# Two-layer normalized block with pooling, index-selected attention and gated mixing

A Trainium2 kernel in Tile, and a series of changes to it. Each change is traced through the code, then its result is given.

The kernel runs two layers over 528 tokens: 16 meta tokens and 512 inputs. Each layer normalizes the rows into `hhi` and `hlo`, projects them with weights split into F32R high and low parts, and combines a pooling branch, attention over selected keys and gates formed by a seven-product block multiplication in `mix_gates`. TensorE and VectorE keep the order in which the code is written (`tc.manual_schedule`), while ScalarE, GpSimd and the DMAs are ordered by data and by slots. Python generators in `fill` and `sel` and the delayed calls in `pend` are interleaved with the matmul groups by `half_done` and `group_done`. Tiles share slots by tag: six for `L`, one each for `R`, `Ahi`, `Alo`, `C` and `D`, and eight PSUM banks split over `d`, `a` and `v`.

## The inputs

The reference program's inputs, by name, type and shape:

~~~text
x: float32 [1, 512, 1024]
meta_tokens: float32 [16, 1024]
norm_gain: float32 [2, 1024]
w_in: float32 [2, 1024, 4808]
q_norm_gain: float32 [2, 64]
k_norm_gain: float32 [2, 64]
pool_w: float32 [2, 4, 128, 128]
pool_b: float32 [2, 512]
pool_scale: float32 [2, 512]
w_branch_a: float32 [2, 512, 1024]
w_branch_b: float32 [2, 512, 1024]
w_out: float32 [2, 1024, 1024]
~~~

## The kernel

This version passes the check below. Parts that the changes do not touch are left out, as marked.

~~~python
from collections import deque
from contextlib import ExitStack, nullcontext
import concourse.bass as bass
import concourse.tile as tile
from concourse import mybir
from concourse._compat import with_exitstack
F32 = mybir.dt.float32
F32R = mybir.dt.float32r
AF = mybir.ActivationFunctionType
OP = mybir.AluOpType
AX = mybir.AxisListType
D = 1024
KT = D // 128
T = 528
NM = 16
NH = 8
HD = 64
EPS = 1e-6
BIG = 1e30
TAKEN = -3e38
IDX_SCALE = (NH ** -0.5) * (HD ** -0.5)
TOK = [(0, 16), (16, 128), (144, 128), (272, 128), (400, 128)]
HB = 272
NCOL = 968
LB = 6
R_ATT = (1.4, 1.1)
FULL = 0.88
CAP = 1.5
W0 = 3
LAG0 = 2
# ... lines 31 to 33 left out
FI = 6
QN = 2
R_IDX = 3
UF = 2
QI = 3
LEAD = 5
NK = [144, 272, 400, 528]
KPARTS = [[(0, 144)], [(0, 272)], [(0, 400)], [(0, 272), (272, 256)]]
KV = 200
class Metered:
    def __init__(self, engine, cost):
        self.engine, self.cost, self.us = engine, cost, 0.0
    def __getattr__(self, name):
        fn = getattr(self.engine, name)
        def call(*a, **k):
            self.us += self.cost(name, *a)
            return fn(*a, **k)
        return call
def cols(ap):
    n = 1
    for d in ap.shape[1:]:
        n *= d
    return n
def pe_cost(name, out, a, b):
    if name == "transpose":
        return 0.056 if a.dtype == F32R else 0.107
    n = cols(b)
    if a.dtype == F32R:
        return n / 2400
    return 4 * n / 2400 / (2 if out.shape[0] <= 64 else 1)
def dve_cost(name, out, a=None, *rest):
    if name == "memset":
        return 0.1
    n = max(cols(out), cols(a))
    return 0.1 + n * (0.00052 if name in ("tensor_copy", "tensor_scalar") else 0.00104)
@with_exitstack
def tile_block(ctx: ExitStack, tc: tile.TileContext, x, meta, w_in, pool_w, w_a, w_b, w_out, rows, hgain, c_tab, out):
    nc = tc.nc
    act, gp = nc.scalar, nc.gpsimd
    pe, dve = Metered(nc.tensor, pe_cost), Metered(nc.vector, dve_cost)
    one = ctx.enter_context(tc.tile_pool(name="one", bufs=1))
    wpool = ctx.enter_context(tc.tile_pool(name="wpool", bufs=2))
    tmp = ctx.enter_context(tc.tile_pool(name="tmp", bufs=2))
    psum = ctx.enter_context(tc.tile_pool(name="psum", bufs=4, space=bass.MemoryType.PSUM))
    ctx.enter_context(tc.manual_schedule(engines={mybir.EngineType.PE, mybir.EngineType.DVE}))
    def f(ap):
        return ap.bitcast(F32)
    BANKS = {"d": 3, "a": 4, "v": 1}
    def bank(tag, dt=F32):
        return psum.tile([128, 512], dt, tag=tag, name=tag, bufs=BANKS[tag])
    def w_rows(w, c0, cols):
        return w.rearrange("(k p) e -> p k e", p=128)[:, :, c0:c0 + cols]
    chunks = []
    mixed = set()
    for l in range(2):
        wi = w_rows(w_in[l], 0, w_in.shape[2])
        chunks.append([(wi[:, :, 512:640], 0), (wi[:, :, 2688:2816], 128)])
        mb = [3784, 4040, 4296, 4552]
        order = [2176, 2432, 1664, 1920, 1408, 1152, 0, 640, 896, 256]
        chunks += [[(wi[:, :, c:c + 256], 0)] for c in order]
        chunks += [[(w_rows(w_b[l], c, 512), 0)] for c in (0, 512)]
        mixed |= set(range(len(chunks), len(chunks) + 8))
        chunks += [[(wi[:, :, c:c + 256], 0)] for c in (*mb, 2760, 3016, 3272, 3528)]
        chunks += [[(w_rows(w_a[l], c, 512), 0)] for c in (0, 512)]
        chunks += [[(w_rows(w_out[l], c, 256), 0)] for c in (0, 256, 512, 768)]
    W = {"load": 0, "prep": 0, "use": 0}
    raws, ready = {}, {}
    def w_load():
        c = W["load"]
        if c >= len(chunks):
            return
        W["load"] += 1
        kt = chunks[c][0][0].shape[1]
        cols = 2048 // kt
        raws[c] = []
        for s in range(2):
            r = wpool.tile([128, kt // 2, cols], F32, tag="raw", name="raw", bufs=3)
            for src, o in chunks[c]:
                nc.sync.dma_start(r[:, :, o:o + src.shape[2]], src[:, s * kt // 2:(s + 1) * kt // 2, :])
            raws[c].append(r)
# ... lines 114 to 117 left out
    def prep_one():
        popped[0] += 1
        prep_q.popleft()()
    def w_tile():
        return wpool.tile([128, 1024], F32R, tag="w", name="w", bufs=8)
    def w_prep_enqueue(eng=dve):
# ... lines 124 to 133 left out
        parts = ready[c] = ([], [])
        def split(which):
            t = w_tile().rearrange("p (k e) -> p k e", e=cols)
            parts[which].extend(t[:, k] for k in range(kt // 2))
            return t
        his = {}
        def high(s):
            his[s] = split(0)
            act.copy(his[s], raws[c][s])
        def low(s):
            eng.tensor_sub(split(1), raws[c][s], f(his[s]))
            if s == 1:
                del raws[c]
                w_load()
        def second():
            low(0)
            high(1)
        prep_q.extend((lambda: high(0), second, lambda: low(1)))
    def mixed_prep(c):
        r0, r1 = raws[c]
        blk = {"a11": r0[:, :, 0:128], "a21": r0[:, :, 128:256], "a12": r1[:, :, 0:128], "a22": r1[:, :, 128:256]}
        src = {"a11": "a11", "a12": "a12", "a22": "a22", "s3": "a11", "s2": "a11", "s1": "a21", "s4": "a12"}
        ops = ready[c]
        def hi(n):
            t = w_tile().rearrange("p (s k e) -> p s k e", s=2, k=4)
            ops[n] = t
            act.copy(t[:, 0], blk[src[n]])
        def lo(n):
            dve.tensor_sub(ops[n][:, 1], blk[src[n]], f(ops[n][:, 0]))
        def mix(eng, n, x, y, op):
            eng.tensor_tensor(blk[src[n]], blk[src[x]], blk[src[y]], op=op)
        def i0():
            hi("a11")
        def i1():
            lo("a11")
            mix(gp, "s3", "a11", "a21b", OP.subtract)
        def i2():
            hi("s3")
            hi("a12")
            mix(gp, "s1", "a21b", "a22", OP.add)
        def i3():
            lo("s3")
            lo("a12")
            mix(dve, "s2", "a22", "s3", OP.subtract)
            hi("s1")
        def i4():
            lo("s1")
            hi("s2")
        def i5():
            lo("s2")
            mix(dve, "s4", "a12", "s2", OP.subtract)
            hi("a22")
        def i6():
            lo("a22")
            hi("s4")
        def i7():
            lo("s4")
            del raws[c]
            w_load()
        def counted(fn):
            def item():
                fn()
                progress[c] += 1
            return item
        src["a21b"] = "a21"
        progress[c] = 0
        return [counted(fn) for fn in (i0, i1, i2, i3, i4, i5, i6, i7)]
    def flush_prep():
        while prep_q:
            prep_one()
    def chunk(ahead=True):
        flush_prep()
        c = W["use"]
        W["use"] += 1
        if ahead:
            w_prep_enqueue()
        return ready.pop(c)
    pend = deque()
    fill = deque()
    count = [0]
    rate = [1]
    def later(fn, n=2):
        pend.append((count[0] + n, fn))
    def pump(n=1):
        for _ in range(n):
            while fill:
                try:
                    next(fill[0])
                    break
                except StopIteration:
                    fill.popleft()
# ... lines 225 to 227 left out
    def half_done():
        credit[0] += rate[0] / 2
        n = int(credit[0])
        credit[0] -= n
        pump(n)
    def group_done():
        count[0] += 1
        due = [p for p in pend if p[0] <= count[0]]
        for p in due:
            pend.remove(p)
        for p in due:
            p[1]()
        if prep_q and hold[0]:
            hold[0] -= 1
            prep_one()
        half_done()
        spare[0] += FULL * (pe.us - seen[0]) - (dve.us - seen[1])
        spare[0] = min(spare[0], CAP)
        seen[0], seen[1] = pe.us, dve.us
        while spare[0] > 0 and sel:
            before = dve.us
            try:
                next(sel[0])
            except StopIteration:
                sel.popleft()
            spare[0] -= dve.us - before
        seen[1] = dve.us
    def flush():
        while pend:
            pend.popleft()[1]()
    def drain():
        while fill:
            pump()
    warm = one.tile([128, 1], F32, name="warm")
    ones = one.tile([128, 1], F32, name="ones")
    dve.memset(ones, 1.0)
    act.activation(warm, ones, AF.Exp)
    idle = tmp.tile([128, 544], F32R, tag="L", name="idle", bufs=LB)
    gp.memset(f(idle), 0.0)
    gp.tensor_copy(idle[:, :512], f(idle[:, :512]))
    def spin(n):
        ps = bank("d")
        for _ in range(n):
            pe.matmul(ps[:, :512], idle[:, :128], idle[:, :512], start=True, stop=True)
    spin(W0)
    consts = one.tile([128, NCOL], F32, name="consts")
    par = one.tile([32, 128], F32, name="par")
    gains = one.tile([128, 2, 2, 64], F32, name="gains")
    xt = one.tile([128, 4, D], F32, tag="C", name="xt")
    mt = one.tile([16, D], F32, tag="Alo", name="mt")
    dma = nc.sync.dma_start
    dma(consts[:, :128], c_tab[:, :128])
    dma(mt, meta)
    dma(par, rows)
    dma(xt[:, 0, :], x[0, 0:128, :])
    dma(xt[:, 1, :], x[0, 128:256, :])
    w_load()
    for t in range(2, 4):
        dma(xt[:, t, :], x[0, t * 128:(t + 1) * 128, :])
    dma(consts[:, 128:], c_tab[:, 128:])
    dma(gains, bass.AP(tensor=hgain.tensor, offset=hgain.offset, ap=[[0, 128], [128, 2], [64, 2], [1, 64]]))
    w_load()
    ident = consts[:, 0:128]
    rect = consts[:, 128:192].rearrange("p (g c) -> p g c", g=4)
# ... lines 292 to 295 left out
    identr = one.tile([128, 128], F32R, name="identr")
    act.copy(identr, ident)
    mhalf = one.tile([128, 1], F32, name="mhalf")
    dve.memset(mhalf, -0.5)
    parT = one.tile([128, 32], F32, name="parT")
    psc = one.tile([128, 8], F32, name="psc")
    RES = [one.tile([128, KT, T], F32, tag="R", name="res")]
    dram = ctx.enter_context(tc.tile_pool(name="dram", bufs=1, space=bass.MemoryType.DRAM))
    KK = one.tile([128, 2, T], F32R, name="KK")
    KI = {}
    V = one.tile([128, 4, 64], F32, name="V")
    VM = one.tile([16, 64], F32, name="VM")
    wab = one.tile([128, 4, NH], F32, name="wab")
    wsg = one.tile([128, 4, NH], F32, name="wsg")
    Cq = one.tile([128, 5, 64], F32, name="Cq")
    Sq = one.tile([128, 5, 64], F32, name="Sq")
    Ck = one.tile([128, 5, 64], F32, name="Ck")
    Sk = one.tile([128, 5, 64], F32, name="Sk")
    BV = one.tile([128, 4, 2, 64], F32, name="BV")
    def small(n, name):
        return tmp.tile([128, n], F32, tag=f"sm{n}", name=name, bufs=6)
    def sheet(n, name):
        if n > HB:
            return tmp.tile([128, 544], F32, tag="L", name=name, bufs=LB)
        return tmp.tile([128, HB], F32, tag="tt", name=name, bufs=6)
    def tables(l):
        gk = tmp.tile([128, 64], F32, tag="gk", name="gk", bufs=1)
        gp.tensor_scalar(gk, gains[:, 1, l], -0.125, None, op0=OP.mult)
        gq = gains[:, 0, l]
        def bc(g):
            return g[:, None, :].to_broadcast([128, 5, 64])
        def sw(g):
            return g.rearrange("p (a d) -> p a d", a=2)[:, None, ::-1, :].to_broadcast([128, 5, 2, 32])
        s4 = stab.rearrange("p t (a d) -> p t a d", a=2)
        for tab, g, w in ((Ck, gk, Sk), (Cq, gq, Sq)):
            gp.tensor_tensor(tab, ctab, bc(g), op=OP.mult)
            gp.tensor_tensor(w.rearrange("p t (a d) -> p t a d", a=2), s4, sw(g), op=OP.mult)
    def inv_rms(o, i):
        if i is not None:
            gp.tensor_scalar(o, i, EPS, None, op0=OP.add)
        gp.tensor_tensor(o, o, mhalf[:o.shape[0], :1].to_broadcast(list(o.shape)), op=OP.pow)
    hhi = one.tile([128, KT, T], F32R, name="hhi")
    hlo = one.tile([128, KT, T], F32R, name="hlo")
    H = hhi, hlo
    def norm_half(l, hf, rstd, lag=1, pool=(1, 3, 5, 7)):
        a, n = (0, HB) if hf == 0 else (HB, T - HB)
        rb = bank("a")
        for t in ((0, 1, 2) if hf == 0 else (3, 4)):
            s, m = TOK[t]
            pe.transpose(rb[:, s - a:s - a + m], rstd[:m, t:t + 1].to_broadcast([m, 128]), ident[:m, :m])
        ts_ = {}
        for k in range(KT + lag):
            if k < KT:
                t = ts_[k] = tmp.tile([128, 544], F32, tag="L", name="t", bufs=LB)
                dve.scalar_tensor_tensor(t[:, :n], RES[0][:, k, a:a + n], parT[:, l * 8 + k:l * 8 + k + 1], rb[:, :n],
                                         op0=OP.mult, op1=OP.mult)
                end = act.copy(hhi[:, k, a:a + n], t[:, :n])
            if k >= lag:
                j = k - lag
                t = ts_.pop(j)
                (gp if j in pool else dve).tensor_sub(hlo[:, j, a:a + n], t[:, :n], f(hhi[:, j, a:a + n]))
        return end.ins
    def tok_group(t, w, e=256):
        s, m = TOK[t]
        ps = bank("d")
        for h in H:
            for k in range(KT):
                pe.matmul(ps[:m, :e], h[:, k, s:s + m], w[0][k][:, :e], start=k == 0 and h is hhi, stop=False)
                if h is hlo and k == 3:
                    half_done()
        for k in range(KT):
            pe.matmul(ps[:m, :e], hhi[:, k, s:s + m], w[1][k][:, :e], start=False, stop=k == KT - 1)
        return ps
    def tok_trio(w, mid):
        hi, lo = H
        pss = [bank("v"), bank("d"), bank("d")]
        first, last_ = range(KT // 2), range(KT // 2, KT)
        for a, b, ks in ((hi, w[0], first), (lo, w[0], first), (hi, w[0], last_), (lo, w[0], last_),
                         (hi, w[1], range(KT))):
# ... lines 375 to 381 left out
        return pss
    def dense(w, mt_, a, n, rhs=H, kt=KT, late=False):
        ps = bank("d")
        c = slice(mt_ * 128, (mt_ + 1) * 128)
        steps = [(w[0], r, k) for k in range(kt) for r in rhs] + [(w[1], rhs[0], k) for k in range(kt)]
        if late:
            steps.sort(key=lambda e: e[1] is rhs[1])
        parts = max(n * kt // 1024, 1)
        for e, (ww, r, k) in enumerate(steps):
            pe.matmul(ps[:, :n], ww[k][:, c], r[:, k, a:a + n], start=e == 0, stop=e == len(steps) - 1)
            if (e + 1) % (len(steps) // parts) == 0 and e + 1 < len(steps):
                (group_done if (e + 1) * 4 // len(steps) == 2 and parts == 4 else half_done)()
        return ps
    def swapped(ap, h):
        return ap.rearrange("p (h a d) -> p h a d", h=h, a=2)[:, :, ::-1, :]
    def kv_post(l, t, ps):
        s, m = TOK[t]
        p2 = ps[:m, :256].rearrange("p (g c) -> p g c", g=2)[:, :, 0:64]
        sq = tmp.tile([128, 64], F32, tag="tt", name="sq", bufs=6)
# ... lines 401 to 404 left out
        t1 = tmp.tile([128, HB], F32, tag="tt", name="t1", bufs=6)
        t2 = tmp.tile([128, HB], F32, tag="tt", name="t2", bufs=6)
# ... lines 407 to 418 left out
            def meta_values():
                rp = bank("a")
                pe.matmul(rp[:, :64], repl, VM, start=True, stop=True)
                for h in range(NH):
                    dve.tensor_scalar(BV[:, h // 2, h % 2, :], rp[:, :64], hmask[:, h:h + 1], None, op0=OP.mult)
            later(meta_values, 3)
        gp.tensor_tensor(t1[:m, :128], t1[:m, :128], t2[:m, :128], op=OP.add)
        ks = tmp.tile([128, 4, 128], F32R, tag="P", name="ks", bufs=3)
        k4 = ks[:m].rearrange("p (g a) (b d) -> p g a b d", g=2, b=2)
        b1 = v1[:, :, None, :].to_broadcast([m, 2, 2, 64])
        def second():
            dve.tensor_scalar(t1[:m, :64], t1[:m, :64], rk[:m], None, op0=OP.mult)
            act.copy(k4[:, :, 0], b1)
        def third():
            dve.tensor_sub(k4[:, :, 1], b1, f(k4[:, :, 0]))
        def trans():
            tp = bank("a", F32R)
            for j in range(4):
                pe.transpose(tp[:, j * 128:j * 128 + m], ks[:m, j, :], identr[:m, :m])
            t4 = f(tp).rearrange("p (g j c) -> p g j c", g=2, j=2)
            act.copy(KK[:, :, s:s + m], t4[:, 0, :, :m])
            act.copy(KI[0][:, :, s:s + m], t4[:, 1, :, :m])
# ... lines 441 to 443 left out
    def q_post(t, ps, normed, dst):
        s, m = TOK[t]
        p3 = ps[:m, :256].rearrange("p (h d) -> p h d", h=4)
        t1 = tmp.tile([128, HB], F32, tag="tt", name="t1", bufs=6)
        t2 = tmp.tile([128, HB], F32, tag="tt", name="t2", bufs=6)
        v1 = t1[:m, :256].rearrange("p (h d) -> p h d", h=4)
        C, S = (Cq[:m, t], Sq[:m, t]) if normed else (ctab[:m, t], stab[:m, t])
        dve.tensor_tensor(v1, p3, C[:, None, :].to_broadcast([m, 4, 64]), op=OP.mult)
        dve.tensor_tensor(t2[:m, :256].rearrange("p (h a d) -> p h a d", h=4, a=2), swapped(ps[:m, :256], 4),
                          S.rearrange("p (a d) -> p a d", a=2)[:, None, :, :].to_broadcast([m, 4, 2, 32]), op=OP.mult)
        if normed:
            sq = tmp.tile([128, HB], F32, tag="tt", name="sq", bufs=6)
            act.activation(sq[:m, :256], ps[:m, :256], AF.Square, scale=HD ** -0.5)
            ss = small(4, "ss4")
            dve.tensor_reduce(ss[:m], sq[:m, :256].rearrange("p (h d) -> p h d", h=4), axis=AX.X, op=OP.add)
            rq = small(4, "rq")
            inv_rms(rq[:m], ss[:m])
        gp.tensor_tensor(t1[:m, :256], t1[:m, :256], t2[:m, :256], op=OP.add)
        if normed:
            qs = tmp.tile([128, 544], F32R, tag="L", name="qs", bufs=LB)[:, :512].rearrange("p (h c) -> p h c", h=4)
        else:
            qs = tmp.tile([128, 4, 128], F32R, tag="P", name="qs", bufs=3)
        def second():
            if normed:
                dve.tensor_tensor(v1, v1, rq[:m, :, None].to_broadcast([m, 4, 64]), op=OP.mult)
            act.copy(qs[:m, :, 0:64], v1)
        def third():
            dve.tensor_sub(qs[:m, :, 64:128], v1, f(qs[:m, :, 0:64]))
        def trans():
            tp = bank("a", F32R)
            for h in range(4):
                pe.transpose(tp[:, h * 128:h * 128 + m], qs[:m, h, :], identr[:m, :m])
            act.copy(dst, f(tp).rearrange("p (h c) -> p h c", h=4)[:, :, :m])
        later(second, 1)
        later(third, QN if normed else QI)
        later(trans, QN + 1 if normed else QI + 1)
    SC = {}
    def index_steps(i, g, qS):
        n = NK[i]
        for hh in range(4):
            h = 4 * g + hh
            r = tmp.tile([128, 544], F32, tag="L", name="r", bufs=LB)
# ... lines 486 to 494 left out
    def accumulate(i, h, r):
        n = NK[i]
        if h == 0:
            SC[i] = tmp.tile([128, n], F32, tag=f"sc{i}", name=f"sc{i}", bufs=1)
# ... lines 499 to 524 left out
    QS = {}
    SIL = {}
    split_q = []
    def attention(ensure):
        st, pvs, pms = {}, {}, {}
        def logits(u):
            i, j = divmod(u, 4)
            if j == 0:
                ensure(i)
                pms[i] = tmp.tile([128, NH, 16], F32, tag="pm", name="pm")
            st[u] = []
            for hh in range(2):
                h = 2 * j + hh
                qS = QS[i, h // 4][:, h % 4, :]
                for pi, (o, w) in enumerate(KPARTS[i]):
                    ps = bank("a")
                    pe.matmul(ps[:, :w], qS, KK[:, 0, o:o + w], start=True, stop=False)
                    pe.matmul(ps[:, :w], qS, KK[:, 1, o:o + w], start=False, stop=True)
                    st[u].append((hh, pi, o, w, ps))
        def soft(u):
            i, j = divmod(u, 4)
            n = NK[i]
            mn, sm = small(2, "mn"), small(2, "sm")
            L = {}
            for hh, pi, o, w, ps in st[u]:
                if pi == 0:
                    L[hh] = tmp.tile([128, 544], F32, tag="L", name="lt", bufs=LB)
                e = min(w, n - o)
                dve.tensor_tensor_reduce(L[hh][:, o:o + e], ps[:, :e], SC[i][:, n - 1::-1] if i == 0 else SC[i][:, o:o + e], 1.0,
                                         3e38 if pi == 0 else mn[:, hh:hh + 1], op0=OP.add, op1=OP.min,
                                         accum_out=mn[:, hh:hh + 1])
            for hh in range(2):
                act.activation(L[hh][:, :n], L[hh][:, :n], AF.Exp, scale=-1.0, bias=mn[:, hh:hh + 1],
                               accum_out=sm[:, hh:hh + 1])
            st[u] = L, sm
        def scale(u):
            i, j = divmod(u, 4)
            n = NK[i]
            L, sm = st[u]
            rs = small(2, "rs")
            dve.reciprocal(rs, sm)
            for hh in range(2):
                act.activation(L[hh][:, 16:n], L[hh][:, 16:n], AF.Copy, scale=rs[:, hh:hh + 1])
                dve.tensor_scalar(pms[i][:, 2 * j + hh, :], L[hh][:, 0:16], rs[:, hh:hh + 1], None, op0=OP.mult)
            st[u] = L
        def turn(u):
            i = u // 4
            L = st[u]
            pts = []
            for b0 in range(1, i + 2, 2):
# ... lines 575 to 580 left out
                pt = tmp.tile([128, 4, 128], F32, tag="P", name="pt", bufs=3)
# ... lines 582 to 584 left out
        def values(u):
            i, j = divmod(u, 4)
            if j == 0:
                pvs[i] = bank("v")
            for bs, pt in st.pop(u):
                for x_, b in enumerate(bs):
                    for p in range(2):
                        pe.matmul(pvs[i][64 * p:64 * p + 64, j * 128:(j + 1) * 128], V[:, b - 1, :],
                                  pt[:, 2 * x_ + p, :], start=j == 0 and b == 1, stop=False, skip_group_check=True)
        def meta_turn(i):
            tp = bank("a")
            pe.transpose(tp[:, :128], pms[i].rearrange("p h c -> p (h c)"), ident)
            pt = tmp.tile([128, 128], F32, tag="ptm", name="ptm", bufs=1)
            act.copy(pt, tp[:, :128])
            pms[i] = pt
        def meta_values(i):
            for j in range(4):
                pe.matmul(pvs[i][:, j * 128:(j + 1) * 128], BV[:, j].rearrange("p a d -> p (a d)"), pms[i],
                          start=False, stop=True, skip_group_check=True)
        def gated(i):
            s = TOK[i + 1][0]
            dst = SIL["a"][:, :, s:s + 128]
            dve.tensor_tensor(dst, pvs[i].rearrange("p (a c) -> p a c", a=4), dst, op=OP.mult)
            split_q.append((s, 128))
        for u in range(-1, 17):
            if u + 1 < 16:
                logits(u + 1)
            if 0 <= u < 16:
                scale(u)
            if u >= 1:
                values(u - 1)
                if u % 4 == 0:
                    meta_values(u // 4 - 1)
            yield
            if u + 1 < 16:
                soft(u + 1)
            if u >= 1 and u % 4 == 0:
                gated(u // 4 - 1)
            if 0 <= u < 16:
                turn(u)
                if u % 4 == 3:
                    meta_turn(u // 4)
            yield
    def meta_attn(qm):
        ps = bank("a")
        q = qm.rearrange("p h c -> p (h c)")
        pe.matmul(ps[:, :16], q, KK[:, 0, 0:16], start=True, stop=False)
        pe.matmul(ps[:, :16], q, KK[:, 1, 0:16], start=False, stop=True)
        yield
        mn, sm = small(1, "mmn"), small(1, "msm")
        lt = tmp.tile([128, 544], F32, tag="L", name="lt", bufs=LB)
# ... lines 636 to 644 left out
        pt = tmp.tile([128, 4, 2, 16], F32, tag="P", name="pt", bufs=3)
        act.copy(pt[:16], tp[:16, :128].rearrange("p (a b c) -> p a b c", a=4, b=2))
        yield
        pv = bank("v")
        for p in range(2):
            pe.matmul(pv[64 * p:64 * p + 64, :64], VM, pt[:16, :, p, :], start=True, stop=True)
        yield
        dst = SIL["a"][:, :, 0:16]
        dve.tensor_tensor(dst, pv[:, :64].rearrange("p (a c) -> p a c", a=4), dst, op=OP.mult)
        split_q.append((0, 16))
        yield
    def sums_of_h(s0, n2):
        ts_ = one.tile([128, 2, 2, 4, T // 2], F32R, tag="R", name="hsum")
        t1_ = one.tile([128, 2, 4, T // 2], F32R, tag="Alo", name="hsum1")
        x1 = [tmp.tile([128, 2, n2], F32, tag="B", name="x1", bufs=9) for _ in range(2)]
        full = slice(s0, s0 + 2 * n2)
        c0, c1 = slice(s0, s0 + n2), slice(s0 + n2, s0 + 2 * n2)
        ab, xs = {}, {}
        def whole(i):
            for k in (i, i + 4):
                t = ab[k] = tmp.tile([128, 544], F32, tag="L", name="hsheet", bufs=LB)
                gp.tensor_tensor(t[:, :2 * n2], f(hhi[:, k, full]), f(hlo[:, k, full]), op=OP.add)
        def dest(n, i, s):
            if n == 4:
                return H[s][:, i, c1]
            return ts_[:, n - 2, s, i, :n2]
        def sums(i):
            a, b = ab.pop(i), ab.pop(i + 4)
            a0, a1, b0, b1 = a[:, :n2], a[:, n2:2 * n2], b[:, :n2], b[:, n2:2 * n2]
            t1 = x1[i // 2][:, i % 2]
            t = {n: sheet(n2, f"x{n}")[:, :n2] for n in (3, 2, 4)}
            dve.tensor_tensor(t1, a1, a0, op=OP.subtract)
            dve.tensor_tensor(t[3], b1, a1, op=OP.subtract)
            dve.tensor_tensor(t[2], b1, t1, op=OP.subtract)
            dve.tensor_tensor(t[4], b0, t[2], op=OP.subtract)
            for n in (3, 2, 4):
                act.copy(dest(n, i, 0), t[n])
            xs[i] = t
        def lows(i):
            for n, t in xs.pop(i).items():
                dve.tensor_sub(dest(n, i, 1), t, f(dest(n, i, 0)))
        def last_sum():
            for g in range(2):
                act.copy(t1_[:, 0, 2 * g:2 * g + 2, :n2], x1[g])
            for g in range(2):
                dve.tensor_sub(t1_[:, 1, 2 * g:2 * g + 2, :n2], x1[g], f(t1_[:, 0, 2 * g:2 * g + 2, :n2]))
        def step(n, slots):
            i, r = divmod(n * 16 // slots, 4)
            if r == 0:
                whole(i)
                if slots == 8 and i:
                    lows(i - 1)
            elif r == 2:
                sums(i)
            elif r == 3:
                lows(i)
            if n == slots - 1:
                for i in list(xs):
                    lows(i)
        operands = {
            "a11": lambda s, k: H[s][:, k, c0],
            "a12": lambda s, k: H[s][:, 4 + k, c0],
            "s4": lambda s, k: H[s][:, 4 + k, c1],
            "s1": lambda s, k: t1_[:, s, k, :n2],
            "s2": lambda s, k: ts_[:, 0, s, k, :n2],
            "s3": lambda s, k: ts_[:, 1, s, k, :n2],
            "a22": lambda s, k: H[s][:, k, c1],
        }
        return step, last_sum, operands
    ROLES = [(0, 1, 2), (2, 0, 1), (1, 2, 0)]
    NEEDS = {"a11": 1, "a12": 3, "s2": 5, "s1": 4, "s3": 3, "s4": 7, "a22": 6}
    def mix_gates(zb, ta, s0, n2, operands, splits, alos):
        base = popped[0]
        for q in range(8):
# ... lines 719 to 723 left out
            U, S, X = (bs[r] for r in ROLES[q % 3])
            done = [0]
            def product(ps, name, start):
                while progress[c] <= NEEDS[name]:
                    prep_one()
                B, wt = operands[name], ops[name]
                for k in range(4):
                    for e, (x, y) in enumerate(((0, 0), (0, 1), (1, 0))):
                        pe.matmul(ps[:, :n2], wt[:, x, k], B(y, k), start=start and k == e == 0,
                                  stop=k == 3 and e == 2, skip_group_check=True)
            def end():
                done[0] += 1
                group_done()
                if popped[0] < base + 8 * q + done[0] + LEAD and prep_q:
                    prep_one()
            def gate(eh, t, src, in_sheet):
                j = 2 * q + eh
                cs = slice(s0 + t * n2, s0 + (t + 1) * n2)
                if q < 4:
                    th = src if in_sheet else sheet(n2, "th")[:, :n2]
                    act.activation(th, src, AF.Tanh, scale=0.5)
                    d = zb[:, j, cs]
                    later(lambda: dve.scalar_tensor_tensor(d, th, 1.0, d, op0=OP.add, op1=OP.mult), 1)
                else:
                    act.activation(ta[j - KT][:, cs], src, AF.Tanh, scale=0.5)
            def total(eh, t, ps, part):
                o = sheet(n2, "c")[:, :n2]
                dve.tensor_tensor(o, ps[:, :n2], part, op=OP.add)
                gate(eh, t, o, True)
            def out(ps, name):
                o = sheet(n2, name)[:, :n2]
                act.copy(o, ps[:, :n2])
                return o
            if q >= 4:
                for j in (2 * q - KT, 2 * q + 1 - KT):
                    ta[j] = tmp.tile([128, T], F32, tag="B", name="ta", bufs=9)
            product(U, "a11", True)
            p1 = out(U, "p1")
            end()
            product(X, "a12", True)
            end()
# ... lines 765 to 784 left out
    ss0 = one.tile([128, 5], F32, name="ss0")
    rstd = one.tile([128, 5], F32, name="rstd0")
    dve.memset(ss0, 1.0)
    junk = one.tile([128, D], F32, tag="Ahi", name="junk")
    def x_half(hf, after=None):
        a, n = (0, HB) if hf == 0 else (HB, T - HB)
        ts_ = (0, 1, 2) if hf == 0 else (3, 4)
# ... lines 792 to 817 left out
    def second_x():
        x_half(1, halved)
        tables(0)
    hooks = {0: second_x, 1: lambda: norm_half(0, 1, rstd, LAG1)}
    for l in range(2):
# ... lines 823 to 825 left out
        KI[0] = one.tile([128, 2, T], F32R, tag="C", name="KI")
        rate[0] = R_IDX
        def index_queries(t, g, w):
            qi = tmp.tile([128, 4, 128], F32R, tag="B", name="qi", bufs=9)
            ps = tok_group(t, w)
            later(lambda: q_post(t, ps, False, qi), 1)
            later(lambda: fill.append(index_steps(t - 1, g, qi)), FI)
# ... lines 833 to 852 left out
        if l == 0:
            qm = one.tile([128, NH, 16], F32R, name="qm")
        def queries(g):
            w = chunk()
            for t in range(0 if l == 0 else 1, 5):
                if t == 0:
                    dst = qm[:, 4 * g:4 * g + 4, :]
                else:
                    dst = QS[t - 1, g] = tmp.tile([128, 4, 128], F32R, tag="B", name="qq", bufs=9)
                ps = tok_group(t, w)
                later(lambda t=t, ps=ps, dst=dst: q_post(t, ps, True, dst), 1)
                group_done()
        kept = dram.tile([128, KT, T], F32, name=f"kept{l}")
        for k in range(KT):
            later(lambda k=k, kept=kept, r=RES[0]: dma(kept[:, k, :], r[:, k, :]), 1 + k)
        sb = one.tile([128, 4, T], F32, tag="D", name="silb")
# ... lines 869 to 879 left out
        pw = one.tile([128, 4, 128], F32, tag="pw", name="pw")
        nc.sync.dma_start(pw, pool_w[l].rearrange("g c d -> c g d"))
        mhi = one.tile([128, 4, T], F32R, tag="Ahi", name="mhi")
        mlo = one.tile([128, 4, T], F32R, tag="Alo", name="mlo")
        def finish(j, u, cur):
            dve.scalar_tensor_tensor(cur[:, 16:544], cur[:, 16:544], 1.0 / (2 << j), u[:, 16:544], op0=OP.mult,
                                     op1=OP.subtract)
        def mix(j, u, pj, l=l, pw=pw, sb=sb, mhi=mhi, mlo=mlo, halves=halves):
            b = parT[:, 16 + 4 * l + j:17 + 4 * l + j]
            s = psc[:, 4 * l + j:4 * l + j + 1]
            pss = []
            for hf, a, n, o in halves:
                ps = bank("a")
                pe.matmul(ps[:, :n], pw[:, j, :], pj[:, 16 + a:16 + a + n], start=True, stop=True)
                pss.append(ps)
            def second():
                for (hf, a, n, o), ps in zip(halves, pss):
                    d = sb[:, j, a:a + n]
                    dve.scalar_tensor_tensor(d, ps[:, :n], b, d, op0=OP.add, op1=OP.mult)
                    act.activation(mhi[:, j, a:a + n], d, AF.Copy, scale=s)
            def third():
                for hf, a, n, o in halves:
                    dve.scalar_tensor_tensor(mlo[:, j, a:a + n], sb[:, j, a:a + n], s, f(mhi[:, j, a:a + n]),
                                             op0=OP.mult, op1=OP.subtract)
            later(second, 1)
            later(third, 2)
        drain()
        for c in (1, 0):
            w = chunk()
            for mi in (1, 0):
                j = 2 * c + mi
                u = tmp.tile([128, 544], F32, tag="L", name="u", bufs=LB)
# ... lines 912 to 917 left out
                for e in range(j + 1):
                    d = 1 << e
                    lo_ = 2 * d - 1
                    nxt = other if other is not None else tmp.tile([128, 544], F32, tag="L", name="us", bufs=LB)
# ... lines 922 to 927 left out
        zb = one.tile([128, KT, T], F32, tag="C", name="zb")
        ta = {}
        queries(0)
        sa = one.tile([128, 4, T], F32, tag="D", name="sila")
# ... lines 932 to 944 left out
        def attend():
            def ensure(i):
                while len(sel) > (1 if i < 2 else 0):
                    try:
                        next(sel[0])
                    except StopIteration:
                        sel.popleft()
            yield from attention(ensure)
            if l == 0:
                yield from meta_attn(qm)
        fill.append(attend())
        rate[0] = R_ATT[l]
        s0, n2 = (0, T // 2) if l == 0 else (16, (T - 16) // 2)
        sums, last_sum, operands = sums_of_h(s0, n2)
        for c in range(2):
            w = chunk()
            if c == 1:
                hold[0] = 4
            for mi in range(4):
                j = 4 * c + mi
                for hf, a, n, o in halves:
                    ps = dense(w, mi, a, n, (mhi, mlo), 4)
                    act.copy(zb[:, j, a:a + n], ps[:, :n])
                    sums((c * 4 + mi) * len(halves) + (hf if l == 0 else 0), 8 * len(halves))
                    group_done() if hf else half_done()
        hold[0] = 10 ** 6
        last_sum()
        ahi = one.tile([128, 4, T], F32R, tag="Ahi", name="ahi")
        alo = one.tile([128, 4, T], F32R, tag="Alo", name="alo")
        alo_q = []
        def splits():
            while split_q:
                a, n = split_q.pop(0)
                act.copy(ahi[:, :, a:a + n], sa[:, :, a:a + n])
                alo_q.append((a, n))
        def alos():
            while alo_q:
                a, n = alo_q.pop(0)
                dve.tensor_sub(alo[:, :, a:a + n], sa[:, :, a:a + n], f(ahi[:, :, a:a + n]))
        if l == 0:
            tables(1)
        mix_gates(zb, ta, s0, n2, operands, splits, alos)
        drain()
        splits()
        alos()
        flush()
        for c in range(2):
            w = chunk()
            for mi in range(4):
                j = 4 * c + mi
                for hf, a, n, o in (halves if l == 0 else [(0, 16, HB - 16, 0), (1, HB, T - HB, 0)]):
                    ps = dense(w, mi, a, n, (ahi, alo), 4, True)
                    d = ta[j][:, a:a + n]
                    dve.scalar_tensor_tensor(d, d, 1.0, ps[:, :n], op0=OP.add, op1=OP.mult)
                    dve.tensor_add(d, d, zb[:, j, a:a + n])
                    act.copy(hhi[:, j, a:a + n], d)
                    gp.tensor_sub(hlo[:, j, a:a + n], d, f(hhi[:, j, a:a + n]))
                    if hf:
                        group_done()
                if c == 0:
                    if mi == 0:
                        RES[0] = one.tile([128, KT, T], F32, tag="R", name="res")
                    for k in (2 * mi, 2 * mi + 1):
                        dma(RES[0][:, k, :], kept[:, k, :])
        if l == 0:
            sq = tmp.tile([128, 544], F32, tag="L", name="sqs", bufs=LB)
            mm = one.tile([128, 5], F32, name="msq")
            dve.memset(mm, 1.0)
            def out_group(w, mi, j, halves):
                for hf, a, n, o in halves:
# ... lines 1015 to 1019 left out
                    elif j < KT - 1:
                        t = tmp.tile([128, HB], F32, tag="tt", name="tq", bufs=6)
                        act.activation(t[:, :n], d, AF.Square, scale=D ** -0.5)
                        gp.tensor_tensor(sq[:, a:a + n], sq[:, a:a + n], t[:, :n], op=OP.add)
                    else:
                        t = last[hf] = tmp.tile([128, HB], F32, tag="tt", name="tl", bufs=6)
                        act.activation(t[:, :n], d, AF.Square, scale=D ** -0.5)
                    group_done()
            last = {}
            def stats(hf):
                sp = bank("a")
                for t in ((0, 1, 2) if hf == 0 else (3, 4)):
                    s, m = TOK[t]
                    o = s - hf * HB
                    pe.matmul(sp[:m, t:t + 1], sq[:, s:s + m], ones, start=True, stop=False)
                    pe.matmul(sp[:m, t:t + 1], last[hf][:, o:o + m], ones, start=False, stop=True)
                c = slice(0, 3) if hf == 0 else slice(3, 5)
                for m, cc in ((16, slice(0, 1)), (128, slice(1, 3))) if hf == 0 else ((128, c),):
                    dve.tensor_scalar(mm[:m, cc], sp[:m, cc], EPS, None, op0=OP.add)
                inv_rms(mm[:, c], None)
# ... lines 1040 to 1056 left out
        else:
            for c in range(4):
                w = chunk()
                for t in range(1, 5):
# ... lines 1061 to 1066 left out
                    rt = tmp.tile([128, HB], F32, tag="tt", name="rt", bufs=6)
# ... lines 1068 to 1073 left out
                    ot = tmp.tile([128, HB], F32, tag="tt", name="ot", bufs=6)
# ... lines 1075 to 1077 left out
_INS = ['x', 'meta_tokens', 'w_in', 'pool_w', 'w_branch_a', 'w_branch_b', 'w_out']
_OUT = (1, 512, 1024)
_INV_FREQ = [
# ... lines 1081 to 1084 left out
def _tables():
# ... lines 1086 to 1096 left out
    tab[:16, 192:320] = np.tile(np.eye(16), (1, 8))
# ... lines 1098 to 1102 left out
def kernel(**inputs):
# ... lines 1104 to 1112 left out
    for name, a in given:
        arrays[f"in_{name}_dram"] = a
        args.append(nc.dram_tensor(f"in_{name}_dram", a.shape, mybir.dt.from_np(a.dtype), kind="ExternalInput").ap())
    args.append(nc.dram_tensor("out_0_dram", _OUT, F32, kind="ExternalOutput").ap())
# ... lines 1117 to 1121 left out
~~~

## The check

Each version is built for the chip and then run in the instruction-level simulator with its race detector on. The run must end, and the outputs must be finite and agree with the reference within bounds. A version can fail by a data race (a PSUM bank conflict among them), a semaphore race, a deadlock, NaN or inf, wrong values, a read of memory that it has not written, or a refusal by the build. The simulator fills memory that was never written with NaN and refuses most reads of bytes that still belong to an earlier tile. Tile gives a tile its slot at its first write; tiles of one tag take their slots in the order in which the code first writes them, while other ready work may be reordered; a deadlock over slots is found when the kernel is built.

## Change 1, to the kernel above

~~~diff
--- before.py
+++ after.py
@@ -656,7 +656,8 @@
     def sums_of_h(s0, n2):
         ts_ = one.tile([128, 2, 2, 4, T // 2], F32R, tag="R", name="hsum")
         t1_ = one.tile([128, 2, 4, T // 2], F32R, tag="Alo", name="hsum1")
-        x1 = [tmp.tile([128, 2, n2], F32, tag="B", name="x1", bufs=9) for _ in range(2)]
+        x1 = [tmp.tile([128, 2, n2], F32, tag="B", name="x1", bufs=9),
+              tmp.tile([128, 2, n2], F32, tag="L", name="x1", bufs=LB)]
         full = slice(s0, s0 + 2 * n2)
         c0, c1 = slice(s0, s0 + n2), slice(s0 + n2, s0 + 2 * n2)
         ab, xs = {}, {}
~~~

The second of the two `x1` tiles in `sums_of_h` moves from tag `B` with nine slots to tag `L` with `LB` slots. Two things are to be checked: whether `L` can serve every tile first written while `x1[1]` is held from `sums(2)` until `last_sum`, and whether a `[128, 2, n2]` tile fits an `L` slot for both values of `n2`.

`sums(2)` first writes `x1[1]`, at `n` = 10 of 16 or 5 of 8, and `last_sum` reads it. Five `group_done` calls of this loop have passed by then, and a `q_post` has its `trans` due after three. The printed first writes of `L` left in the span are `hsheet` in `whole(3)` and `lt` in `soft`. At `sums(2)` one `hsheet` pair and one `lt` pair are live, so `x1[1]` is the fifth tile.

The peak is a `soft(u + 1)` between `whole(3)` and `sums(3)`: `x1[1]`, two `hsheet`, two `lt` of `u` and two new `lt`, seven for six slots. The second new `lt` waits for `turn(u)`, the last user of `L = st[u]`. `scale(u)` was issued one step earlier, and the transposes that feed `pt` are TensorE work. `soft` has already read the `hh` = 0 banks, so at least two of four `a` banks are free, and VectorE's wait ends.

`n2` is 264 or 256, so `[128, 2, n2]` takes 528 or 512 F32 columns. `hsheet` and `lt` make each `L` slot 544 columns wide.

Verdict: it passes the check.

Result: the version passed the check.

## Change 2, to the kernel above

~~~diff
--- before.py
+++ after.py
@@ -23,8 +23,8 @@
 HB = 272
 NCOL = 968
 LB = 6
-R_ATT = (1.4, 1.1)
-FULL = 0.88
+R_ATT = (1.8, 1.7)
+FULL = 1.0
 CAP = 1.5
 W0 = 3
 LAG0 = 2
@@ -56,16 +56,16 @@
     return n
 def pe_cost(name, out, a, b):
     if name == "transpose":
-        return 0.056 if a.dtype == F32R else 0.107
+        return 0.082 if a.dtype == F32R else 0.107
     n = cols(b)
     if a.dtype == F32R:
-        return n / 2400
+        return max(n / 2167, 0.107)
     return 4 * n / 2400 / (2 if out.shape[0] <= 64 else 1)
 def dve_cost(name, out, a=None, *rest):
     if name == "memset":
         return 0.1
     n = max(cols(out), cols(a))
-    return 0.1 + n * (0.00052 if name in ("tensor_copy", "tensor_scalar") else 0.00104)
+    return 0.15 + n * (0.00052 if name in ("tensor_copy", "tensor_scalar") else 0.00104)
 @with_exitstack
 def tile_block(ctx: ExitStack, tc: tile.TileContext, x, meta, w_in, pool_w, w_a, w_b, w_out, rows, hgain, c_tab, out):
     nc = tc.nc
@@ -84,7 +84,7 @@
     def w_rows(w, c0, cols):
         return w.rearrange("(k p) e -> p k e", p=128)[:, :, c0:c0 + cols]
     chunks = []
-    mixed = set()
+    mixed, by_dma = set(), set()
     for l in range(2):
         wi = w_rows(w_in[l], 0, w_in.shape[2])
         chunks.append([(wi[:, :, 512:640], 0), (wi[:, :, 2688:2816], 128)])
@@ -92,6 +92,7 @@
         order = [2176, 2432, 1664, 1920, 1408, 1152, 0, 640, 896, 256]
         chunks += [[(wi[:, :, c:c + 256], 0)] for c in order]
         chunks += [[(w_rows(w_b[l], c, 512), 0)] for c in (0, 512)]
+        by_dma |= set(range(len(chunks) - 10, len(chunks)))
         mixed |= set(range(len(chunks), len(chunks) + 8))
         chunks += [[(wi[:, :, c:c + 256], 0)] for c in (*mb, 2760, 3016, 3272, 3528)]
         chunks += [[(w_rows(w_a[l], c, 512), 0)] for c in (0, 512)]
@@ -148,7 +149,20 @@
         def second():
             low(0)
             high(1)
-        prep_q.extend((lambda: high(0), second, lambda: low(1)))
+        def minus(s):
+            t = split(1)
+            act.activation(t, raws[c][s], AF.Copy, scale=-1.0)
+            gp.dma_start(t, raws[c][s], accum_op=OP.add)
+        def plus(s):
+            t = split(0)
+            act.copy(t, raws[c][s])
+            if s == 1:
+                del raws[c]
+                w_load()
+        if c in by_dma:
+            prep_q.extend((lambda: minus(0), lambda: minus(1), lambda: plus(0), lambda: plus(1)))
+        else:
+            prep_q.extend((lambda: high(0), second, lambda: low(1)))
     def mixed_prep(c):
         r0, r1 = raws[c]
         blk = {"a11": r0[:, :, 0:128], "a21": r0[:, :, 128:256], "a12": r1[:, :, 0:128], "a22": r1[:, :, 128:256]}
@@ -330,10 +344,11 @@
         for tab, g, w in ((Ck, gk, Sk), (Cq, gq, Sq)):
             gp.tensor_tensor(tab, ctab, bc(g), op=OP.mult)
             gp.tensor_tensor(w.rearrange("p t (a d) -> p t a d", a=2), s4, sw(g), op=OP.mult)
-    def inv_rms(o, i):
+    def inv_rms(o, i, eng=gp):
+        half = mhalf[:o.shape[0], :1].to_broadcast(list(o.shape))
         if i is not None:
-            gp.tensor_scalar(o, i, EPS, None, op0=OP.add)
-        gp.tensor_tensor(o, o, mhalf[:o.shape[0], :1].to_broadcast(list(o.shape)), op=OP.pow)
+            eng.tensor_scalar(o, i, EPS, None, op0=OP.add)
+        gp.tensor_tensor(o, o, half, op=OP.pow)
     hhi = one.tile([128, KT, T], F32R, name="hhi")
     hlo = one.tile([128, KT, T], F32R, name="hlo")
     H = hhi, hlo
@@ -457,7 +472,7 @@
             ss = small(4, "ss4")
             dve.tensor_reduce(ss[:m], sq[:m, :256].rearrange("p (h d) -> p h d", h=4), axis=AX.X, op=OP.add)
             rq = small(4, "rq")
-            inv_rms(rq[:m], ss[:m])
+            inv_rms(rq[:m], ss[:m], dve)
         gp.tensor_tensor(t1[:m, :256], t1[:m, :256], t2[:m, :256], op=OP.add)
         if normed:
             qs = tmp.tile([128, 544], F32R, tag="L", name="qs", bufs=LB)[:, :512].rearrange("p (h c) -> p h c", h=4)
@@ -611,13 +626,14 @@
                 logits(u + 1)
             if 0 <= u < 16:
                 scale(u)
+            yield
+            if u + 1 < 16:
+                soft(u + 1)
             if u >= 1:
                 values(u - 1)
                 if u % 4 == 0:
                     meta_values(u // 4 - 1)
             yield
-            if u + 1 < 16:
-                soft(u + 1)
             if u >= 1 and u % 4 == 0:
                 gated(u // 4 - 1)
             if 0 <= u < 16:
@@ -688,19 +704,11 @@
                 act.copy(t1_[:, 0, 2 * g:2 * g + 2, :n2], x1[g])
             for g in range(2):
                 dve.tensor_sub(t1_[:, 1, 2 * g:2 * g + 2, :n2], x1[g], f(t1_[:, 0, 2 * g:2 * g + 2, :n2]))
+        plan = {16: ((1, 5, 8, 12), (4, 8, 11, 15), (5, 9, 12, 16)), 8: ((1, 3, 4, 6), (2, 4, 6, 7), (3, 5, 7, 8))}
         def step(n, slots):
-            i, r = divmod(n * 16 // slots, 4)
-            if r == 0:
-                whole(i)
-                if slots == 8 and i:
-                    lows(i - 1)
-            elif r == 2:
-                sums(i)
-            elif r == 3:
-                lows(i)
-            if n == slots - 1:
-                for i in list(xs):
-                    lows(i)
+            for fn, when in zip((lows, sums, whole), plan[slots][::-1]):
+                if n in when:
+                    fn(when.index(n))
         operands = {
             "a11": lambda s, k: H[s][:, k, c0],
             "a12": lambda s, k: H[s][:, 4 + k, c0],
@@ -981,13 +989,13 @@
             while alo_q:
                 a, n = alo_q.pop(0)
                 dve.tensor_sub(alo[:, :, a:a + n], sa[:, :, a:a + n], f(ahi[:, :, a:a + n]))
-        if l == 0:
-            tables(1)
         mix_gates(zb, ta, s0, n2, operands, splits, alos)
         drain()
         splits()
         alos()
         flush()
+        if l == 0:
+            tables(1)
         for c in range(2):
             w = chunk()
             for mi in range(4):
~~~

The change retunes the cost model and rates, forms ten chunks' low parts per layer with an accumulating DMA, moves `soft`, `tables(1)` and part of `inv_rms`, and drives `step` from a `plan` table. Two things are to be checked: whether `gp.dma_start` in `minus` leaves the right low part in `t` before its readers, and whether `step` receives every `n` that `plan` lists.

`minus(s)` has ScalarE write `t` as `raws[c][s]` times -1.0, the negated F32R high part, and `gp.dma_start(t, raws[c][s], accum_op=OP.add)` adds the raw block. The sum is raw minus high, the low part. The Trainium skill's page "DMA: Bandwidth & Descriptors" ties accumulate and cast to the GpSimd queue, which is used here. All accesses name `t`, so the DMA follows the ScalarE write and the matmuls follow the DMA's completion.

The call passes `(c * 4 + mi) * len(halves) + (hf if l == 0 else 0)`, so `n` runs 0 to 15 of 16, or 0 to 7 of 8. The `lows` rows of `plan` end in 16 and 8, and the old sweep over `xs` is deleted. `lows(3)` never runs.

`ts_[:, 0, 1, 3, :n2]` and `ts_[:, 1, 1, 3, :n2]` therefore stay unwritten. `product` reads them for `s2` and `s3` at `k` = 3, `y` = 1, where the bytes belong to `res`, the earlier tile of tag `R`. `hlo[:, 3, c1]` for `a22` is stale too, but it is written memory, so the `hsum` read is what gets refused. A chip would multiply the old residual.

Verdict: it reads memory that it has not written, or goes out of bounds.

Result: the version read memory that it had not written, or went out of bounds.

~~~text
RuntimeError: Attempt to read data for sbuf tensor hsum_2587 (id: 368) accessed memory that's potentially conflicting with
  - res_110 (line 316, id: 22)
~~~

## Change 3, to the kernel above

~~~diff
--- before.py
+++ after.py
@@ -160,34 +160,37 @@
             act.copy(t[:, 0], blk[src[n]])
         def lo(n):
             dve.tensor_sub(ops[n][:, 1], blk[src[n]], f(ops[n][:, 0]))
-        def mix(eng, n, x, y, op):
-            eng.tensor_tensor(blk[src[n]], blk[src[x]], blk[src[y]], op=op)
+        def mix(eng, to, x, y, op):
+            eng.tensor_tensor(blk[to], blk[x], blk[y], op=op)
         def i0():
             hi("a11")
         def i1():
             lo("a11")
-            mix(gp, "s3", "a11", "a21b", OP.subtract)
+            mix(gp, "a11", "a11", "a21", OP.subtract)
+            hi("a12")
         def i2():
+            lo("a12")
+            blk["s2"] = tmp.tile([128, 544], F32, tag="L", name="s2", bufs=LB)[:, :512].rearrange(
+                "p (k e) -> p k e", k=4)
+            mix(dve, "s2", "a22", "a11", OP.subtract)
+            mix(gp, "a21", "a21", "a22", OP.add)
+        def i3():
+            hi("s2")
+        def i4():
+            lo("s2")
+            mix(dve, "a12", "a12", "s2", OP.subtract)
+            hi("s1")
+        def i5():
+            lo("s1")
             hi("s3")
-            hi("a12")
-            mix(gp, "s1", "a21b", "a22", OP.add)
-        def i3():
+        def i6():
             lo("s3")
-            lo("a12")
-            mix(dve, "s2", "a22", "s3", OP.subtract)
-            hi("s1")
-        def i4():
-            lo("s1")
-            hi("s2")
-        def i5():
-            lo("s2")
-            mix(dve, "s4", "a12", "s2", OP.subtract)
-            hi("a22")
-        def i6():
-            lo("a22")
             hi("s4")
         def i7():
             lo("s4")
+            hi("a22")
+        def i8():
+            lo("a22")
             del raws[c]
             w_load()
         def counted(fn):
@@ -195,9 +198,8 @@
                 fn()
                 progress[c] += 1
             return item
-        src["a21b"] = "a21"
         progress[c] = 0
-        return [counted(fn) for fn in (i0, i1, i2, i3, i4, i5, i6, i7)]
+        return [counted(fn) for fn in (i0, i1, i2, i3, i4, i5, i6, i7, i8)]
     def flush_prep():
         while prep_q:
             prep_one()
~~~

`mixed_prep` now forms its sums in place in the raw blocks, puts `s2` in an `L` tile, and spreads the work over nine items in a new order. Two things are to be checked: whether `src` leads `hi` and `lo` to the block that holds each operand at that moment, and whether `NEEDS` names, for every operand, the item that completes it.

`hi` and `lo` read `blk[src[n]]`, and `src` still maps `"s2"` to `"a11"`. In `i1`, `mix(gp, "a11", "a11", "a21", OP.subtract)` leaves a11 - a21, which is s3, in `blk["a11"]`. In `i2`, `mix(dve, "s2", "a22", "a11", OP.subtract)` puts the real s2 in the new `L` tile `blk["s2"]`. `i3` then calls `hi("s2")`, which copies `blk["a11"]`, and `i4` calls `lo("s2")` on the same block.

`ops["s2"]` thus holds the split of s3, as `ops["s3"]` does after `i5` and `i6`. The other operands are read from the right blocks: s1 in `a21`, and s4 in `a12`, formed from the real `blk["s2"]`. Every `product` on `"s2"` multiplies by finite, fully written, wrong weights, in all eight `q` of both layers.

`NEEDS` no longer matches the items: it names item 4 for s1, 3 for s3 and 6 for a22, while their `lo` calls are now in `i5`, `i6` and `i8`. It is only a floor, since `group_done` and `end` pop items as well. The s2 operand is spoiled earlier, in `i3`, however far `prep_q` has run, and the outputs are wrong.

Verdict: it gives wrong values.

Result: the version gave wrong values.

~~~text
output 0 (1, 512, 1024): relative error 4.552e-01 (under 2e-2 is asked for); farthest at (0, 334, 354): 2.011944532394409 for -1.3418517112731934
~~~
